# A change to a kernel

A Trainium2 kernel in raw Bass. Each change is traced through the code before it is run; then its result is given, and at the end why.

## The inputs

From the reference program:

~~~python
D_MODEL = 2048
BATCH = 1
SEQ = 256
DEPTH = 1
HYENA_WIDTH = 1024
HYENA_ORDER = 2
HYENA_EMB = 33
HYENA_FILTER_HIDDEN = 64
HYENA_FAST_DECAY = 0.3
HYENA_SLOW_DECAY = 1.5
HYENA_TARGET = 1e-2
MLSTM_WIDTH = 1024
MLSTM_HEADS = 4
MLSTM_HEAD_DIM = MLSTM_WIDTH // MLSTM_HEADS
MLSTM_CHUNK = 128
N_MLSTM_GATES = 4 * MLSTM_HEADS
SHORT_CONV = 3
SHORT_CONV_CH = 3 * HYENA_WIDTH + 2 * MLSTM_WIDTH
IN_COLS = SHORT_CONV_CH + 2 * MLSTM_WIDTH + N_MLSTM_GATES + 2 * D_MODEL
FFN_HIDDEN = -(-8 * D_MODEL // (3 * 256)) * 256
RMS_EPS = 1e-6
GLA_HEADS = 4
GLA_DK = D_MODEL // 16
GLA_DV = D_MODEL // 8
GLA_GATE_RANK = 16
GLA_GATE_TAU = 16.0
GLA_CHUNK = 64
CONV_WIDTH = 4
NSA_HEADS = 8
NSA_KV_HEADS = 2
NSA_GROUP = NSA_HEADS // NSA_KV_HEADS
NSA_HEAD_DIM = 128
CMP_BLOCK = 32
CMP_STRIDE = 16
CMP_HIDDEN = 128
SEL_BLOCK = 64
SEL_TOPK = 16
WINDOW = 512
Q_BLOCK = 128
D_FF = -(-8 * D_MODEL // (3 * 256)) * 256
EPS = 1e-6
NEG = -1e30
GLA_QK = GLA_HEADS * GLA_DK
def setup_inputs(seed=0):
    out = dict(first_inputs(seed))
    for name, value in second_inputs(seed + 1).items():
        if name != "x":
            out[name + "_2"] = value
    return out
def setup_inputs(seed=0):
    import zlib
    import numpy as np
    out = dict(_drawn_inputs(seed))
    spreads = {}
    factors = {'filt_freq1': 2.897,
     'attn_norm_g_2': 4.616,
     'gla_gate_w2_2': 3.555,
     'gla_gate_b_2': 171.818,
     'gla_norm_g_2': 6.566,
     'nsa_q_norm_g_2': 8.0,
     'nsa_kc_norm_g_2': 200.0,
     'nsa_ks_norm_g_2': 25.232,
     'nsa_kw_norm_g_2': 23.407,
     'cmp_k_pos_2': 8.0,
     'cmp_v_pos_2': 21.688,
     'ffn_norm_g_2': 13.413}
    for name, (base, spread) in spreads.items():
        noise = np.random.default_rng([zlib.crc32(name.encode()), seed]).standard_normal(out[name].shape)
        drawn = base * np.exp(spread * noise) if base else spread * noise
        out[name] = jnp.asarray(drawn.astype(out[name].dtype))
    for name, factor in factors.items():
        out[name] = (out[name] * factor).astype(out[name].dtype)
    return out
~~~

## The kernel

This version passes the check below. Parts that the changes do not touch are left out, as marked.

~~~python
from contextlib import ExitStack
import math
import numpy as np
import concourse.bass as bass
from concourse import mybir
F32 = mybir.dt.float32
# ... lines 7 to 12 stand in the diff
T = 256
KB = 1024
NEG = -1.0e30
EPS = 1e-6
RU = 16
SU = 8
NRAW = 3
NSPL = 4
AHEAD = 4
VECS = {}
def vec_layout():
    n = 0
    for name, k in (("norm1", 16), ("norm2", 16), ("normf", 16), ("attn", 16), ("ffn", 16),
                    ("cw0", 40), ("cw1", 40), ("cw2", 40), ("cb", 40), ("hb", 16),
                    ("gw0", 16), ("gw1", 16), ("gw2", 16), ("gw3", 16), ("gb", 4), ("gng", 2),
# ... lines 28 to 33 left out
class Signal:
    def __init__(self, sem):
        self.sem, self.n, self.at, self.counted = sem, 0, {}, None
    def restart(self):
        self.n, self.at, self.counted = 0, {}, self.at
    def mark(self, *steps):
        self.n += 1
        for s in steps:
            s = s if isinstance(s, tuple) else (s,)
            assert s not in self.at, s
            self.at[s] = self.n
        return self.sem, 1
    def done(self, *step):
        if self.counted is None:
            return self.sem, 1
        return self.sem, self.counted[step]
# ... lines 50 to 66 left out
class Walk:
# ... lines 68 to 72 left out
    def tiles(self, n):
        for k in range(n):
            yield k
            self.i += 1
            self.passed.update(self.marks.get(self.i, ()))
            self.due += self.rate
            while self.due >= 1.0:
                self.due -= 1.0
                next(self.side, None)
    def rest(self):
        for _ in self.side:
            pass
        self.rate = 0.0
def build(nc, A, out):
    with ExitStack() as ctx:
        def sem(name):
            return ctx.enter_context(nc.semaphore(name))
        wt, m, hy, ml, gl, ns = stages = [
            Stage(sem, n) for n in ("weights", "main", "hyena", "mlstm", "gla", "nsa")]
# ... lines 92 to 98 stand in the diff
        def at(name, shape, dt, off):
            return nc.alloc_sbuf_tensor_at(name, shape, dt, offset=off)
        def bump(name, shape, dt=F32):
            t = at(name, shape, dt, cur[0])
            cur[0] += (int(np.prod(shape[1:])) * 4 + 31) // 32 * 32
            return t
        RAW = bump("RAW", [128, NRAW, RU * 128])
        WH = bump("WH", [128, NSPL, SU * 128], F32R)
# ... lines 107 to 112 left out
        TM = bump("TM", [128, 4, T])
# ... lines 114 to 122 left out
        X = at("X", [128, 2, 2048], F32, xt_off)
        arena = cur[0]
        limit = nc.sbuf_usable_end
        def ar(name, shape, kb, dt=F32):
            off = arena + int(kb * KB)
            assert off + int(np.prod(shape[1:])) * 4 <= limit, name
            return at(name, shape, dt, off)
# ... lines 130 to 132 left out
        def sb(turn):
            return PB[3 + turn % 5]
        def vec(name, j=0, p=128):
            n, k = VECS[name]
            assert j < k
            return VEC[0:p, n + j:n + j + 1]
        SIG = TM[:, :, :].rearrange("p a n -> p (a n)").rearrange("p (h n) -> p h n", h=2)
        def f32(ap):
# ... lines 141 to 146 stand in the diff
            return VY[:, j % 4, :] if j >= 8 else (GQ if j < 4 else GK)[:, j % 4, :]
        def flat(x):
            return x.rearrange("p a n -> p (a n)")
        def flat4(x):
            return x.rearrange("p a b n -> p (a b n)")
        DF = ar("DF", [128, 2, 2, 128], 0)
        DG = ar("DG", [128, 2, 2, 128], 2)
# ... lines 154 to 179 left out
        QK = at("QK", [128, 16, T], F32, xt_off)
# ... lines 181 to 189 left out
        GTT = ar("GTT", [128, 4, 4], 84.25)
        EMT = ar("EMT", [128, 4, 4], 84.5)
        DEN = ar("DEN", [128, 2, 4], 84.75)
        YBH = ar("YBH", [128, 8, T], 0, F32R)
        YBL = ar("YBL", [128, 8, T], 85, F32R)
        MXH = ar("MXH", [128, 16, T], 8, F32R)
        MXL = ar("MXL", [128, 16, T], 44, F32R)
# ... lines 197 to 202 stand in the diff
        OG = ar("OG", [128, 2, 1024], 16)
        GG = ar("GG", [128, 4, T], 24)
        GB = ar("GB", [128, 4, T], 28)
        GE = [ar("GE0", [128, 4, T], 32), ar("GE1", [128, 4, T], 36), GG, ar("GE3", [128, 4, T], 76)]
        GP = ar("GP", [128, 2, 1024], 0)
        OS = ar("OS", [128, 4, 2], 87)
        OR = ar("OR", [128, 4, 2], 87.125)
# ... lines 210 to 212 left out
        LM = at("LM", [128, 7, 128], U8, arena + 46 * KB)
# ... lines 214 to 268 left out
        def low_half(u):
            return (wt.pool if u % 2 and u > 7 else wt.dve).done("wl", u)
        NT = {}
        count = 0
        for name, n in (("a", 20), ("vt", 4), ("o", 4), ("ga", 16), ("gb", 16), ("wo", 8),
                        ("gu1", 44), ("dn1", 8), ("c0", 2), ("lr", 1), ("c1", 2), ("og", 4), ("v", 4),
                        ("kc", 2), ("ks", 2), ("cmp0", 1), ("nq0", 2), ("cmp1", 1), ("vs", 2), ("nq1", 2), ("mg", 8), ("mn", 8), ("gu2", 44), ("dn2", 8)):
# ... lines 276 to 329 left out
        def sync(e):
            w = Walk()
            def raw(n):
# ... lines 333 to 335 left out
                if n >= NRAW:
                    p = n - NRAW
                    if order[p][0] == "w_cmp":
                        e.wait_ge(*wt.pe.done("cmp", p))
# ... lines 340 to 343 left out
            def tiles(n):
                for k in w.tiles(n):
                    if w.i % RU == 1:
                        raw(w.i // RU + NRAW + 1)
                    yield k
            def run(n):
                for _ in tiles(n):
                    pass
            def filter_loads(q):
# ... lines 353 to 355 left out
                e.dma_start(WIN[:, :, :, :], A["win"][qt]).then_inc(landed["win"], 16)
                if q:
                    e.wait_ge(*hy.dve.done("w3l", q - 1))
                e.dma_start(W3[:, :, :], A["filt_w3"][:, o, :, qt * 256:(qt + 1) * 256]).then_inc(landed["w3"], 16)
# ... lines 360 to 370 left out
            def mlstm():
                e.wait_ge(*hy.dve.done("end"))
                e.dma_start(MSK[:, :, :, :], A["mmask"]).then_inc(landed["mmask"], 16)
                e.dma_start(SEL[:, :, :], A["sel4"]).then_inc(landed["sel4"], 16)
# ... lines 375 to 389 left out
            run(2 * 16)
# ... lines 391 to 398 left out
            run(54 * 16)
            w.rest()
            w.beside(mlstm(), 2.115)
            run(16 * 24)
            w.rest()
            e.wait_ge(*ml.dve.done("end"))
            e.wait_ge(*ml.pe.done("end"))
            for g in range(4):
# ... lines 407 to 415 stand in the diff
            e.wait_ge(*wt.pe.done("nt", NT["dn1"] + 7))
            e.dma_start(LM4[:, :, :], A["lmask"]).then_inc(landed["lmask"], 16)
            e.dma_start(RST[:, :], A["reset"]).then_inc(landed["reset"], 16)
            e.dma_start(GW2[:, :], A["gla_gate_w2"]).then_inc(landed["gw2"], 16)
            e.dma_start(AM[:, :], A["amask"]).then_inc(landed["amask"], 16)
            e.dma_start(POS[:, :, :], A["posT"]).then_inc(landed["pos"], 16)
            e.dma_start(CW2[:, :, :], A["cmp_w2"]).then_inc(landed["cw2"], 16)
            e.dma_start(SUM4[:, :], A["sum4"]).then_inc(landed["sum4"], 16)
            e.dma_start(CM[:, :, :, :], A["cmask"]).then_inc(landed["cmask"], 16)
            run(9 * 16)
            w.marks = second_marks(w.i)
            w.beside(second(w, other_levels(), other_outputs(), other_compression(), other_heads(w)), 1.3)
            for name, j, first, of in SECOND:
# ... lines 429 to 435 stand in the diff
                    e.wait_ge(*m.dve.done("x", "dn2", g, h))
                    e.dma_start(out[:, h, columns(g)], X[:, h, columns(g)]).then_inc(stored, 16)
            e.wait_ge(stored, 128)
        def tensor(e):
            w = Walk()
            def side_free(turn):
                for s in (m.act, m.dve, hy.act, hy.dve, ml.act, ml.dve, gl.act, gl.dve, ns.act, ns.dve):
# ... lines 443 to 453 left out
            def ntile(o, hi, lo, ks, steps, ready=None, hooks={}):
                for n in w.tiles(len(ks)):
# ... lines 456 to 462 left out
                    if r == 0:
                        e.wait_ge(*wt.act.done("wh", u))
# ... lines 465 to 469 left out
                    if last or end:
                        t.then_inc(*wt.pe.mark(*(steps if last else ()), *([("unit", u)] if end else ())))
            def tile_row(nt, n=16, ready=None, hooks={}):
                main_free(nt)
                ntile(mb(nt)[:, 0:T], HNH, HNL, range(n), [("nt", nt)], ready, hooks)
            def group(nt, hi, lo, K, ready=None, hooks={}, banks=None, part=None):
                first, count = part or (0, 4 * K)
                for n in w.tiles(count):
# ... lines 478 to 488 left out
                    for r in range(2):
# ... lines 490 to 492 left out
                        if h == 0 and (r == 0 or u == 0):
                            e.wait_ge(*wt.act.done("wh", u, *([r] if u == 0 else [])))
                        e.matmul(o, hi[:, k, x], WH[:, s, c], start=k == 0, stop=False)
                        e.matmul(o, lo[:, k, x], WH[:, s, c], start=False, stop=False)
                        if h == 0 and (r == 0 or u == 0):
                            e.wait_ge(*(wt.dve.done("wl", 0, r) if u == 0 else low_half(u)))
                        t = e.matmul(o, hi[:, k, x], WL[:, s, c], start=False, stop=k == K - 1)
                    steps = ([("nt", nt + h)] if k == K - 1 else []) + ([("unit", u)] if h else [])
                    if steps:
                        t.then_inc(*wt.pe.mark(*steps))
# ... lines 503 to 513 left out
            def turn_x(stage, step, g):
                turn(("hn", stage), X, g, lambda h: e.wait_ge(*m.dve.done(*step, g, h)))
            def turn_projected(g):
                if g == 0:
                    e.wait_ge(landed["ident"], 16)
                turn(("pr",), SIG, g, lambda h: e.wait_ge(*m.act.done("pr", g, h)))
# ... lines 520 to 531 left out
            def turn_hidden(stage, j):
                turn(("z", stage), SIG, j, lambda h: e.wait_ge(*m.dve.done("z", stage, j, h)))
# ... lines 534 to 632 left out
            def mlstm():
# ... lines 634 to 662 left out
                for h in range(4):
# ... lines 664 to 666 left out
                    if h == 0:
                        e.wait_ge(landed["sel4"], 16)
# ... lines 669 to 693 left out
            def levels():
                bz = [wide_bank("z", 0), wide_bank("z", 1)]
                e.wait_ge(*m.act.done("lr"))
                e.wait_ge(landed["gw2"], 16)
# ... lines 698 to 781 left out
            def compression():
# ... lines 783 to 785 left out
                e.wait_ge(landed["sum4"], 16)
# ... lines 787 to 792 left out
                e.wait_ge(landed["cw2"], 16)
# ... lines 794 to 853 left out
            for g in range(14):
# ... lines 855 to 864 left out
                group(NT["a"] + 2 * g, HNH, HNL, 16, None if g else hn_ready(0), hooks, banks)
            w.rest()
            w.beside(mlstm(), 2.115)
            for g in range(4):
                nt = NT["ga"] + 4 * g
# ... lines 870 to 875 left out
            for g in range(4):
                nt = NT["gb"] + 4 * g
# ... lines 878 to 884 left out
                e.wait_ge(*m.dve.done("mx", k // 4, k % 4 // 2))
            for g in range(4):
                group(NT["wo"] + 2 * g, MXH, MXL, 16, None if g else mixed_ready,
                      {16: lambda: turn_x(1, ("x", "wo"), g - 1) if g else turn_mix(3)})
            def ffn(stage, before, gu, dn):
                def hidden_ready(k):
                    e.wait_ge(*m.act.done("hd", stage, k // 4, k % 4 // 2))
                    e.wait_ge(*m.dve.done("hd", stage, k // 4, k % 4 // 2))
# ... lines 893 to 899 stand in the diff
                    if g == 0:
                        hook = lambda: turn_hidden(stage, 10)
                    elif stage == 1:
                        hook = lambda: turn_x(2, ("xn",), g - 1)
                    group(NT[dn] + 2 * g, HDH, HDL, 44, None if g else hidden_ready, {16: hook} if hook else {})
            ffn(1, "wo", "gu1", "dn1")
            def tokens_in_rows():
                b = wide_bank("rstd")
# ... lines 908 to 911 left out
            def turn_group(name, g=0):
                turn((name,), SIG, g, lambda h: e.wait_ge(*m.act.done(name, g, h)))
            def turn_keys():
                turn(("ks",), SIG, 0, lambda h: e.wait_ge(*m.dve.done("ks")))
# ... lines 916 to 930 left out
            group(NT["c0"], HNH, HNL, 16, hn_ready(2), {32: lambda: turn_x(2, ("xn",), 3)})
            tile_row(NT["lr"], 16, None, {2: tokens_in_rows, 8: lambda: turn_group("cg", 0)})
            group(NT["c1"], HNH, HNL, 16)
            w.marks = second_marks(w.i)
            w.beside(second(w, levels(), outputs(), compression(), heads()), 1.3)
            for name, j, first, of in SECOND:
                if name == "og":
                    group(NT["og"] + 2 * j, HNH, HNL, 16, None,
                          {} if j else {8: lambda: turn_group("cg", 1), 32: gates_turned})
                elif name == "v":
                    group(NT["v"] + 2 * j, HNH, HNL, 16, None,
                          {8: lambda: turn_group("vg", 0), 32: lambda: v_turned(0)} if j else {})
                elif name == "kc":
                    group(NT["kc"], HNH, HNL, 16, None, {8: lambda: turn_group("vg", 1), 32: lambda: v_turned(1)})
                elif name == "ks":
                    group(NT["ks"], HNH, HNL, 16, None, {8: lambda: turn_group("kc")})
                elif name == "cmp":
                    nt = NT[f"cmp{j}"]
# ... lines 949 to 951 left out
                    for l in w.tiles(of):
# ... lines 953 to 959 left out
                        if r == RU - 1:
                            t.then_inc(*wt.pe.mark(("cmp", p), *([("nt", nt)] if l == 31 else [])))
                elif name == "nq":
                    group(NT[f"nq{j}"], HNH, HNL, 16, None, {} if j else {24: turn_keys}, None, (first, of))
                elif name == "vs":
                    group(NT["vs"], HNH, HNL, 16, None, {8: lambda: turn_group("nq", 0)})
                else:
# ... lines 967 to 969 left out
                    group(NT["mg"] + 2 * j, MGH, MGL, 8, None, {} if j else {8: lambda: turn_group("nq", 1)})
            w.rest()
            def heads_ready(k):
                e.wait_ge(*ns.act.done("mn", k))
                e.wait_ge(*ns.dve.done("mn", k))
# ... lines 975 to 978 left out
        def scalar(e):
            w = Walk()
            def high(u):
# ... lines 982 to 985 left out
                if same_slot_before(u) >= 0:
                    e.wait_ge(*wt.pe.done("unit", same_slot_before(u)))
                e.activation(WH[:, u % NSPL, :], RAW[:, n % NRAW, half * SU * 128:(half + 1) * SU * 128],
                             ACT.Copy).then_inc(*wt.act.mark(("wh", u)))
            def tiles(n):
                for k in w.tiles(n):
                    if w.i % SU == 0:
                        u = w.i // SU
                        if u == 0:
                            high(2)
                        high(u + NSPL - 1)
                    yield k
            def run(n):
                for _ in tiles(n):
                    pass
            def normed(stage, k, gain, x, scale=True):
                e.activation(HNH[:, k, :], x, ACT.Copy, scale=vec(gain, k)).then_inc(*m.act.mark(("hn", stage, k)))
# ... lines 1003 to 1015 left out
            def filter_high(q):
                e.wait_ge(landed["w3"], 16 * (q + 1))
                if q:
                    e.wait_ge(*hy.pe.done("fw", q - 1, 1))
                e.activation(flat(W3H[:, :, :]), flat(W3[:, :, :]), ACT.Copy).then_inc(*hy.act.mark(("w3h", q)))
            def gated_high(blk):
                for ct in range(2):
                    j = 2 * (blk - 4) + ct
                    e.wait_ge(*hy.dve.done("z2", j))
                    e.activation(YAH[:, j, :], X2[:, j, :], ACT.Copy).then_inc(*hy.act.mark(("ya", j)))
            def hyena():
# ... lines 1027 to 1034 left out
                e.activation(HS[:, :], H2[:, :], ACT.Copy).then_inc(*hy.act.mark("hs"))
                yield from idle(6)
                for blk in range(8):
# ... lines 1038 to 1043 left out
                    e.activation(flat4(UT[:, :, :, :]), bank("turned", blk)[:, :],
                                 ACT.Copy).then_inc(*hy.act.mark(("ut", blk), frees("turned", blk)))
                    for c in range(2):
# ... lines 1047 to 1049 left out
                        e.activation(flat(KT[:, c, :, :]), bank("kt", blk, c)[:, :],
                                     ACT.Copy).then_inc(*hy.act.mark(("kt", blk, c), frees("kt", blk, c)))
# ... lines 1052 to 1055 left out
                    e.activation(flat(KT[:, 0, :, :]), bank("bu", blk, 0)[:, :],
                                 ACT.Copy).then_inc(*hy.act.mark(("bu0", blk), frees("bu", blk, 0)))
# ... lines 1058 to 1064 left out
            def mlstm():
# ... lines 1066 to 1068 left out
                e.activation(fpre, bank("gf")[0:4, :], ACT.Copy).then_inc(*ml.act.mark("f", frees("gf")))
# ... lines 1070 to 1079 left out
                def turned(h):
# ... lines 1081 to 1083 left out
                    e.activation(flat(YBH[:, 2 * h:2 * h + 2, :]), bank("yb", h)[:, :],
                                 ACT.Copy).then_inc(*ml.act.mark(("yb", h)))
# ... lines 1086 to 1107 left out
            def levels():
# ... lines 1109 to 1136 left out
                e.activation(flat(PT2[:, :, :]), bank("level", 7, 0)[:, :],
                             ACT.Copy).then_inc(*gl.act.mark("pt2", frees("level", 7, 0)))
                yield
            def outputs():
# ... lines 1141 to 1163 left out
                for h in range(4):
                    e.wait_ge(*gl.dve.done("z", h))
                    for c in range(2):
                        z = GP[:, c, 256 * h:256 * h + 256]
                        e.activation(z, z, ACT.Copy, scale=OR[:, h, c:c + 1]).then_inc(
# ... lines 1169 to 1182 left out
            def heads():
                for h in range(11):
# ... lines 1185 to 1188 left out
                    if h >= 3:
# ... lines 1190 to 1193 left out
                        e.activation(MNH[:, j, :], bank("values", j)[:, 0:T], ACT.Copy).then_inc(*ns.act.mark(("mn", j)))
                    if 2 <= h < 10:
# ... lines 1196 to 1199 left out
                        e.activation(PTS[:, j % 2, 1, :], bank("p", j, 1)[:, 0:384],
                                     ACT.Copy).then_inc(*ns.act.mark(("pts", j), frees("p", j, 1)))
# ... lines 1202 to 1220 left out
                    if h in (2, 6):
                        g = h // 4
                        for q in (2 * g, 2 * g + 1):
                            e.wait_ge(*ns.pe.done("pct", q))
                            e.activation(PCT[0:15, 2 * q:2 * q + 2, :, :].rearrange("p a b n -> p (a b n)"),
                                         bank("pct", q)[0:15, :], ACT.Copy).then_inc(
# ... lines 1227 to 1229 left out
            e.activation(EPSC[:, 2:3], ONES[:, 0:1], ACT.Copy, scale=ONES[:, 0:1]).then_inc(*m.act.mark())
            e.wait_ge(landed["vec"], 16)
            for k in range(2):
# ... lines 1233 to 1236 left out
                e.activation(WH[:, 0, r], RAW[:, 0, r], ACT.Copy).then_inc(*wt.act.mark(("wh", 0, k), *([("wh", 0)] if k else [])))
# ... lines 1238 to 1245 left out
            def projected(g):
                for h in range(2):
                    nt = NT["a"] + 2 * g + h
                    e.wait_ge(*wt.pe.done("nt", nt))
# ... lines 1250 to 1290 left out
            for g in range(2):
                for k in tiles(64):
                    if g == 0:
                        short_conv(9, k)
                for h in range(2):
                    nt = NT["vt"] + 2 * g + h
                    e.wait_ge(*wt.pe.done("nt", nt))
                    e.wait_ge(*m.dve.done("rtok", 0))
                    e.activation(VT[:, h, 2 * g:2 * g + 2, 0:256],
                                 mb(nt)[:, 0:512].rearrange("p (a n) -> p a n", a=2), ACT.Copy,
                                 scale=RTOK[:, h:h + 1]).then_inc(*m.act.mark(("vt", g, h), ("free", nt)))
            for g in range(2):
                run(64)
                for h in range(2):
                    nt = NT["o"] + 2 * g + h
                    e.wait_ge(*wt.pe.done("nt", nt))
# ... lines 1307 to 1310 left out
            def branch_gate(name, g, h):
                nt = NT[name] + 4 * g + h
                e.wait_ge(*wt.pe.done("nt", nt))
                if g:
                    e.wait_ge(*m.dve.done("mix1" if name == "ga" else "mix", g - 1, h))
                e.activation(SIG[:, h, :], mb(nt)[:, 0:512], ACT.Sigmoid, scale=RTOK[:, h:h + 1]).then_inc(
                    *m.act.mark(("gate", name, g, h), ("free", nt)))
            def mixed(g):
                if g == 0:
                    e.wait_ge(*wt.pe.done("nt", NT["ga"] + 15))
                    e.wait_ge(*ml.dve.done("end"))
                for q in range(2):
                    e.wait_ge(*m.pe.done("mx", g, q))
                    k = 4 * g + 2 * q
                    e.activation(flat(MXH[:, k:k + 2, :]), bank("mx", g, q)[:, :], ACT.Copy).then_inc(
                        *m.act.mark(("mx", g, q)))
            def normed_turned(stage, gain, g):
                for q in range(2):
                    e.wait_ge(*m.pe.done("hn", stage, g, q))
                    for i in range(2):
                        normed(stage, 4 * g + 2 * q + i, gain, bank("hn", stage, g, q)[:, 256 * i:256 * i + 256])
            def token_squares(stage, step, g, kind=0):
                for h in range(2):
                    e.wait_ge(*m.dve.done(*step, g, h))
                    e.activation(SIG[:, h, :], X[:, h, columns(g)], ACT.Square,
                                 accum_out=SSQ[:, kind, h, g:g + 1]).then_inc(*m.act.mark(("sq", stage, kind, g, h)))
# ... lines 1337 to 1340 left out
            def after(n, at, *steps):
                for k in tiles(n):
                    if k == at:
                        for step in steps:
                            step()
            for g in range(4):
                run(64)
# ... lines 1348 to 1351 left out
                run(32)
            w.rest()
            for g in range(4):
                after(64, 18, *([lambda: mixed(g - 1)] if g else []))
                for h in range(2):
                    if g == 0:
                        e.wait_ge(*m.dve.done("mix1", 3, h))
                    branch_gate("gb", g, h)
                run(32)
            for g in range(4):
                if g == 1:
                    e.wait_ge(*wt.pe.done("nt", NT["gb"] + 13))
# ... lines 1364 to 1372 stand in the diff
                        e.activation(flat(HDH[:, k:k + 2, :]), bank("z", stage, j, q)[:, :], ACT.Copy).then_inc(
# ... lines 1374 to 1385 stand in the diff
                        nt = NT[gu] + 4 * j + h
                        e.wait_ge(*wt.pe.done("nt", nt))
                        if j == 0:
# ... lines 1389 to 1395 stand in the diff
                    if stage == 1:
                        token_squares(2, ("x", dn), g)
            def two_norms(g):
                if g == 0:
                    e.wait_ge(*wt.pe.done("nt", NT["gu1"] + 43))
                normed_turned(2, "attn", g)
                token_squares(2, ("xn",), g, 1)
            ffn(1, "wo", "norm2", "gu1", "dn1")
            def evicted(name, nt, g=0, last=None):
                for h in range(2):
                    e.wait_ge(*wt.pe.done("nt", nt + h))
                    if last:
                        e.wait_ge(*m.pe.done(*last, 1))
                    e.activation(SIG[:, h, :], mb(nt + h)[:, 0:512], ACT.Copy, scale=RTOK[:, h:h + 1]).then_inc(
                        *m.act.mark((name, g, h), ("free", nt + h)))
            def conv_first(name, g, q):
                e.wait_ge(*m.pe.done(name, g, q))
                for i in range(2):
# ... lines 1414 to 1416 left out
                    e.activation(conv4_to(j), bank(name, g, q)[:, 256 * i:256 * i + 256], ACT.Copy,
# ... lines 1418 to 1422 left out
            def head_squares(h, to):
                e.wait_ge(*m.act.prev())
                for i in range(4):
                    x = slice(128 * i, 128 * i + 128)
                    e.activation(JUNK[:, x], SIG[:, h, x], ACT.Square,
# ... lines 1428 to 1446 left out
            def keys_taken(q):
                e.wait_ge(*m.pe.done("ks", 0, q))
                e.wait_ge(*m.dve.done("gkq"))
                e.activation(flat(NKS[:, q, :, :]), bank("ks", 0, q)[:, :], ACT.Copy, scale=GKQ[:, q:q + 1]).then_inc(
                    *m.act.mark(("nks", q), frees("ks", 0, q)))
            for k in tiles(64):
# ... lines 1453 to 1462 left out
                if k == 57:
                    e.wait_ge(*m.dve.done("rstd", 2))
                    for h in range(2):
                        e.activation(ST[:, h, 0:128], ONES[:, :], ACT.Copy, scale=RTOK[:, h:h + 1]).then_inc(
# ... lines 1467 to 1472 left out
            for k in tiles(64):
                if k == 5:
                    e.wait_ge(*m.dve.done("lr"))
                    e.activation(LR[:, :], LRS[0:16, :], ACT.Copy).then_inc(*m.act.mark("lr"))
# ... lines 1477 to 1482 left out
            for name, j, first, of in SECOND:
# ... lines 1484 to 1505 left out
                if name == "og":
                    for h in range(2):
                        e.wait_ge(*wt.pe.done("nt", nt + 2 * j + h))
# ... lines 1509 to 1518 left out
                if name == "vs":
                    for h in range(2):
                        e.wait_ge(*wt.pe.done("nt", nt + h))
                        e.activation(NVT[:, :, h, :], mb(nt + h)[:, 0:512].rearrange("p (a n) -> p a n", a=2),
                                     ACT.Copy, scale=RTOK[:, h:h + 1]).then_inc(
                                         *m.act.mark(("vs", h), ("free", nt + h)))
                if name == "cmp" and first:
                    e.wait_ge(*wt.pe.done("nt", nt))
                    e.activation(HIDT[:, j, :], mb(nt)[:, 0:128], ACT.Copy).then_inc(*m.act.mark(("hidt", j), ("free", nt)))
            w.rest()
            for g in range(4):
                if g == 1:
                    e.wait_ge(*wt.pe.done("nt", NT["nq1"] + 1))
# ... lines 1532 to 1534 left out
        def vector(e):
            w = Walk()
            def low(u):
# ... lines 1538 to 1540 left out
                e.wait_ge(*wt.act.done("wh", u))
                e.tensor_tensor(WL[:, u % NSPL, :], RAW[:, n % NRAW, half * SU * 128:(half + 1) * SU * 128],
                                f32(WH[:, u % NSPL, :]), ALU.subtract).then_inc(*wt.dve.mark(("wl", u)))
            def tiles(n):
                for k in w.tiles(n):
                    if w.i % SU == 1:
                        u = w.i // SU
                        if u == 0:
                            low(2)
                        low(u + NSPL - 1)
                    yield k
            def run(n):
                for _ in tiles(n):
                    pass
            def normed(stage, k, gain, x):
                e.wait_ge(*m.act.done("hn", stage, k))
                e.scalar_tensor_tensor(out=HNL[:, k, :], in0=x, scalar=vec(gain, k), in1=f32(HNH[:, k, :]),
                                       op0=ALU.mult, op1=ALU.subtract).then_inc(*m.dve.mark(("hn", stage, k)))
# ... lines 1559 to 1571 left out
            def scaled(nt, dst, steps):
                e.wait_ge(*wt.pe.done("nt", nt))
# ... lines 1574 to 1585 left out
                    e.scalar_tensor_tensor(out=y[:, 0:T - 1], in0=b[:, 256 * i + 1:256 * i + T], scalar=vec("cw2", j),
                                           in1=y[:, 0:T - 1], op0=ALU.mult, op1=ALU.add).then_inc(
                                               *m.dve.mark(("conv", j), *([frees("pr", g, q)] if i else [])))
            def filters(q):
                for c in range(2):
                    e.wait_ge(*hy.pe.done("fw", q, c))
                    if c == 0:
                        e.wait_ge(landed["win"], 16 * (q + 1))
# ... lines 1594 to 1599 left out
            def hyena():
# ... lines 1601 to 1605 left out
                def reduced(i):
# ... lines 1607 to 1614 left out
                    e.tensor_scalar(k, k, magic, None, ALU.subtract).then_inc(*d.mark())
# ... lines 1616 to 1621 left out
                def filter_low(q):
# ... lines 1623 to 1625 left out
                    e.tensor_tensor(flat(W3L[:, :, :]), flat(W3[:, :, :]), f32(flat(W3H[:, :, :])),
                                    ALU.subtract).then_inc(*d.mark(("w3l", q)))
# ... lines 1628 to 1649 left out
                def gated_low(blk):
                    for j in (2 * blk - 8, 2 * blk - 7):
                        e.wait_ge(*hy.act.done("ya", j))
                        e.tensor_tensor(YAL[:, j, :], X2[:, j, :], f32(YAH[:, j, :]), ALU.subtract).then_inc(
# ... lines 1654 to 1661 left out
                e.tensor_tensor(HS[64:128, :], H2[64:128, :], f32(HS[64:128, :]), ALU.subtract).then_inc(*d.mark("hs"))
# ... lines 1663 to 1667 left out
                for blk in range(8):
# ... lines 1669 to 1699 left out
                    e.tensor_tensor(Y[:, :, 1, :], M1[:, :, 0, :], M1[:, :, 1, :], ALU.subtract).then_inc(
# ... lines 1701 to 1712 left out
            def mlstm():
# ... lines 1714 to 1725 left out
                e.scalar_tensor_tensor(out=fl[0], in0=fl[3], scalar=0.0, in1=fl[0], op0=ALU.min,
                                       op1=ALU.subtract).then_inc(*d.mark())
# ... lines 1728 to 1735 left out
                e.tensor_tensor(fl[2], bank("gi")[0:4, :], fl[1], ALU.subtract).then_inc(*d.mark(frees("gi")))
# ... lines 1737 to 1780 left out
                def turned(h):
                    e.wait_ge(*ml.act.done("yb", h))
                    e.tensor_tensor(flat(YBL[:, 2 * h:2 * h + 2, :]), bank("yb", h)[:, :],
                                    f32(flat(YBH[:, 2 * h:2 * h + 2, :])), ALU.subtract).then_inc(
                                        *d.mark(("yb", h), frees("yb", h), *(["end"] if h == 3 else [])))
                for h in range(4):
# ... lines 1787 to 1789 left out
                    if h == 0:
                        e.wait_ge(landed["mmask"], 16)
# ... lines 1792 to 1821 left out
            def levels():
# ... lines 1823 to 1834 left out
                e.scalar_tensor_tensor(out=flat(GG[:, :, :]), in0=flat(GG[:, :, :]), scalar=0.0,
                                       in1=flat(GE[0][:, :, :]), op0=ALU.min, op1=ALU.subtract).then_inc(*d.mark())
                e.wait_ge(*d.prev())
                e.wait_ge(landed["reset"], 16)
# ... lines 1839 to 1848 left out
                def before(lv):
# ... lines 1850 to 1853 left out
                    if lv < 7:
# ... lines 1855 to 1857 left out
                        e.tensor_tensor(x[:, :, 0, :], end, g[:, :, 0, :], ALU.subtract).then_inc(*d.mark(("a", lv)))
                        return
                    e.tensor_tensor(GT7[:, :], GB[:, :, 63], GB[:, :, 127], ALU.add).then_inc(*d.mark())
                    e.tensor_tensor(ge[:, :, 64:128], GB[:, :, 127:128].broadcast_to([128, 4, 64]), GB[:, :, 64:128],
                                    ALU.subtract).then_inc(*d.mark())
                    e.wait_ge(*d.prev())
                    e.tensor_tensor(ge[:, :, 0:64], GT7[:, :].unsqueeze(2).broadcast_to([128, 4, 64]), GB[:, :, 0:64],
                                    ALU.subtract).then_inc(*d.mark(("a", lv)))
# ... lines 1866 to 1894 left out
            def outputs():
# ... lines 1896 to 1905 left out
                def turned(h):
                    e.wait_ge(*gl.act.done("mg", h))
                    for v in range(2):
                        j = 2 * h + v
                        e.scalar_tensor_tensor(out=MGL[:, j, :], in0=bank("mg", h)[:, v * T:(v + 1) * T],
                                               scalar=vec("gng", v), in1=f32(MGH[:, j, :]), op0=ALU.mult,
                                               op1=ALU.subtract).then_inc(*d.mark(*(
# ... lines 1913 to 1946 left out
            def values(h):
                e.wait_ge(*ns.act.done("mn", h))
                e.tensor_tensor(MNL[:, h, :], bank("values", h)[:, 0:T], f32(MNH[:, h, :]), ALU.subtract).then_inc(
# ... lines 1950 to 1952 left out
            def compressed(g):
# ... lines 1954 to 1959 left out
                if g == 0:
                    e.wait_ge(landed["cmask"], 16)
# ... lines 1962 to 1969 left out
                e.tensor_tensor(pc, pc, sma[:, :, 0:1].broadcast_to([128, 8, 15]),
                                ALU.subtract).then_inc(*ns.dve.mark(("cx", g)))
# ... lines 1972 to 1998 left out
            def heads():
                d = ns.dve
                for h in range(11):
# ... lines 2002 to 2013 left out
                    if h < 8:
                        if h >= 3:
                            e.wait_ge(*ns.pe.done("turned", h - 3, 1))
                        if h == 0:
                            e.wait_ge(landed["amask"], 16)
# ... lines 2019 to 2052 left out
            for k in range(2):
                r = slice(512 * k, 512 * k + 512)
                normed(0, k, "norm1", XT[:, k, :])
                e.wait_ge(*wt.act.done("wh", 0, k))
                e.tensor_tensor(WL[:, 0, r], RAW[:, 0, r], f32(WH[:, 0, r]), ALU.subtract).then_inc(
# ... lines 2058 to 2080 left out
            for k in tiles(16 * 16):
# ... lines 2082 to 2085 left out
            def after(n, at, *steps):
                for k in tiles(n):
                    if k == at:
                        for step in steps:
                            step()
            def lows(dst, name, done, g):
                for q in range(2):
                    k = 4 * g + 2 * q
                    e.wait_ge(*m.act.done(*done, g, q))
                    e.tensor_tensor(flat(dst[0][:, k:k + 2, :]), bank(*name, g, q)[:, :], f32(flat(dst[1][:, k:k + 2, :])),
                                    ALU.subtract).then_inc(*m.dve.mark((*done, g, q), frees(*name, g, q)))
            def mixed(g):
                lows((MXL, MXH), ("mx",), ("mx",), g)
            def normed_turned(stage, gain, g):
                for q in range(2):
                    for i in range(2):
                        k, b = 4 * g + 2 * q + i, bank("hn", stage, g, q)[:, 256 * i:256 * i + 256]
                        if i == 0:
                            e.wait_ge(*m.act.done("hn", stage, k + 1))
                        e.scalar_tensor_tensor(out=HNL[:, k, :], in0=b, scalar=vec(gain, k), in1=f32(HNH[:, k, :]),
                                               op0=ALU.mult, op1=ALU.subtract).then_inc(
                                                   *m.dve.mark(("hn", stage, k), *([frees("hn", stage, g, q)] if i else [])))
            def residual(name, g):
                for h in range(2):
                    nt = NT[name] + 2 * g + h
                    e.wait_ge(*wt.pe.done("nt", nt))
# ... lines 2112 to 2118 left out
            for g in range(4):
                run(64)
                run(32)
                if g == 0:
                    e.wait_ge(*hy.dve.done("end"))
                for h in range(2):
                    nt = NT["ga"] + 4 * g + 2 + h
                    e.wait_ge(*wt.pe.done("nt", nt))
                    e.wait_ge(*m.act.done("gate", "ga", g, h))
                    e.tensor_tensor(MIX[:, h, columns(g)], SIG[:, h, :], mb(nt)[:, 0:512], ALU.mult).then_inc(
                        *m.dve.mark(("free", nt), ("mix1", g, h)))
            w.rest()
            for g in range(4):
                after(64, 22, *([lambda: mixed(g - 1)] if g else []))
                run(32)
                for h in range(2):
                    nt = NT["gb"] + 4 * g + 2 + h
                    e.wait_ge(*wt.pe.done("nt", nt))
                    e.wait_ge(*m.act.done("gate", "gb", g, h))
                    e.tensor_tensor(SIG[:, h, :], SIG[:, h, :], mb(nt)[:, 0:512], ALU.mult).then_inc(
                        *m.dve.mark(("free", nt)))
                    e.wait_ge(*m.dve.prev())
                    e.tensor_tensor(MIX[:, h, columns(g)], SIG[:, h, :], MIX[:, h, columns(g)], ALU.add).then_inc(
                        *m.dve.mark(("mix", g, h)))
            for g in range(4):
                after(64, 22, (lambda: normed_turned(1, "norm2", g - 1)) if g else (lambda: mixed(3)))
                e.wait_ge(landed[f"xx{g}"], 16)
                residual("wo", g)
# ... lines 2147 to 2162 stand in the diff
                        e.wait_ge(*m.act.done("silu", stage, j, h))
                        e.scalar_tensor_tensor(out=SIG[:, h, :], in0=mb(nt)[:, 0:512], scalar=RTOK[:, h:h + 1],
                                               in1=SIG[:, h, :], op0=ALU.mult, op1=ALU.mult).then_inc(
                                                   *m.dve.mark(("z", stage, j, h), ("free", nt)))
                for g in range(4):
                    after(4 * 44, 22, *([lambda: hidden(10)] if g == 0 else [lambda: normed_turned(2, "attn", g - 1)]
                                        if stage == 1 else []))
                    residual(dn, g)
                    if stage == 1:
                        e.wait_ge(landed[f"gain{g % 2}"], 16 * (g // 2 + 1))
# ... lines 2173 to 2190 left out
            e.wait_ge(landed["lmask"], 16)
            e.tensor_copy(LM[:, :, :], LM4[:, :, :]).then_inc(*m.dve.mark("lm"))
            for k in tiles(64):
                if k == 38:
                    normed_turned(2, "attn", 3)
# ... lines 2196 to 2210 left out
                if k == 60:
                    for i, gain in enumerate(("ksg", "kwg", "kcg")):
                        e.tensor_tensor(GKQ[:, i:i + 1], vec(gain), vec("qg"), ALU.mult).then_inc(
                            *m.dve.mark(*(["gkq"] if i == 2 else [])))
            for k in tiles(16):
# ... lines 2216 to 2220 left out
            for k in tiles(64):
                if k == 1:
                    scaled(NT["lr"], LRS[:, :], ["lr", ("free", NT["lr"])])
# ... lines 2224 to 2232 left out
            def blocks(x):
                e.wait_ge(*m.pe.done("kc", 0, x))
                if x == 0:
                    e.wait_ge(landed["pos"], 16)
                    e.wait_ge(*gl.pe.done("level", 7))
                    e.memset(CB[:, :, :, 30:32], 0.0).then_inc(*m.dve.mark())
                for g in range(2):
                    win = bank("kc", 0, x)[:, 256 * g:256 * g + 256].rearrange("p (n l) -> p l n", l=16)
# ... lines 2241 to 2266 left out
            for name, j, first, of in SECOND:
# ... lines 2268 to 2292 left out
                if name == "mg":
                    for h in range(2):
                        nt = NT["mg"] + 2 * j + h
                        e.wait_ge(*wt.pe.done("nt", nt))
# ... lines 2297 to 2304 left out
        def gpsimd(e):
            w = Walk()
            def low(u):
# ... lines 2308 to 2310 left out
                e.wait_ge(*wt.act.done("wh", u))
                e.tensor_tensor(WL[:, u % NSPL, :], RAW[:, n % NRAW, half * SU * 128:(half + 1) * SU * 128],
                                f32(WH[:, u % NSPL, :]), ALU.subtract).then_inc(*wt.pool.mark(("wl", u)))
            def tiles(n):
                for k in w.tiles(n):
                    if w.i % SU == 1:
                        low(w.i // SU + NSPL - 1)
                    yield k
            def run(n):
                for _ in tiles(n):
                    pass
# ... lines 2322 to 2328 left out
            def spectra(q):
                for c in range(2):
# ... lines 2331 to 2334 left out
                    e.tensor_tensor(HSD[:, 1, c, :], FW[:, c, 1, :], FW[:, c, 0, :], ALU.subtract).then_inc(
                        *hy.pool.mark(*([("hsd", q)] if c else [])))
            def hyena():
# ... lines 2338 to 2341 left out
                for blk in range(8):
# ... lines 2343 to 2349 left out
                    e.tensor_tensor(flat(KS[:, 1, :, :]), a, b, ALU.subtract).then_inc(*hy.pool.mark(("ks", blk)))
# ... lines 2351 to 2358 left out
                    e.tensor_tensor(flat(UP[:, 1, :, :]), a, b, ALU.subtract).then_inc(*hy.pool.mark(("z", blk)))
# ... lines 2360 to 2362 left out
            def levels():
                yield
                yield
                def after(lv):
# ... lines 2367 to 2378 left out
                    e.tensor_tensor(x[:, :, 1, :], g[:, :, 1, :], g[:, :, 0, v - 1:v].broadcast_to([128, 512 // v, v]),
                                    ALU.subtract).then_inc(*gl.pool.mark(("a", lv)))
# ... lines 2381 to 2428 left out
        for stage in stages:
# ... lines 2430 to 2436 left out
def tiles(w, kt=None):
    K, N = w.shape
    t = w.reshape(K // 128, 128, N // 128, 128).transpose(2, 0, 1, 3)
    return t.reshape(-1, 128, 128)
# ... lines 2441 to 2452 left out
def consts():
# ... lines 2454 to 2470 left out
    win = np.exp((-tl * np.abs(d)[None, :]).astype(f)).astype(np.float32)
# ... lines 2472 to 2508 left out
    c["sum4"] = np.tile(np.eye(32, dtype=np.float32), (4, 1))
# ... lines 2510 to 2585 left out
~~~

## The check

Each version is built for the chip and then run in the instruction-level simulator with its race detector on. The run must end, and the outputs must be finite and agree with the reference within bounds. A version can fail by a data race, a semaphore race, a deadlock, NaN or inf, wrong values, a read of memory that it has not written, or a refusal by the build. The simulator fills memory that was never written with NaN and refuses most reads of bytes that still belong to an earlier tile.

## Change 1, to the kernel above

~~~diff
--- before.py
+++ after.py
@@ -7,6 +7,7 @@
 F32R = mybir.dt.float32r
 I32 = mybir.dt.int32
 U8 = mybir.dt.uint8
+U16 = mybir.dt.uint16
 ALU = mybir.AluOpType
 ACT = mybir.ActivationFunctionType
 AX = mybir.AxisListType
@@ -92,7 +93,7 @@
         raw_landed = [sem(f"raw_landed{i}") for i in range(NRAW)]
         landed = {n: sem(f"{n}_landed") for n in (
             "vec", "x0", "x1", "x2", "x3", "x4", "x5", "x6", "x7", "x8", "raw0", "raw1", "wg", "xx0", "xx1", "xx2", "xx3", "gain0", "gain1", "ident", "df", "dg", "zt", "fw1", "fw2",
-            "win", "w3", "mmask", "sel4", "lmask", "reset", "gw2", "amask", "pos", "cw2", "cmask", "sum4")}
+            "win", "w3", "mmask", "sel4", "lmask", "reset", "gw2", "planes", "amask", "pos", "cw2", "cmask", "sum4")}
         stored = sem("stored")
         base = (nc.sbuf_base + 511) // 512 * 512
         cur = [base]
@@ -141,6 +142,8 @@
             return ap.bitcast(F32)
         def columns(g):
             return slice(512 * g, 512 * g + 512)
+        def planes_landed(stage, j):
+            return landed["planes"], 32 * (j + 1 + (10 if stage == 3 else 0))
         def conv_to(j):
             return QK[:, j - 24, :] if j >= 24 else (V, X1, X2)[j // 8][:, j % 8, :]
         def conv4_to(j):
@@ -197,6 +200,9 @@
         HDH = ar("HDH", [128, 44, T], 0, F32R)
         HDL = ar("HDL", [128, 44, T], 44, F32R)
         GNF = ar("GNF", [128, 2, 512], 88)
+        ZP = at("ZP", [128, 2, 2, 512], U16, arena + 88 * KB)
+        ZTP = at("ZTP", [128, 11, 8, T], U16, arena)
+        ZF = ar("ZF", [128, 44, T], 44)
         GQ = ar("GQ", [128, 4, T], 0)
         GK = ar("GK", [128, 4, T], 4)
         VTG = ar("VTG", [128, 2, 1024], 8)
@@ -407,9 +413,23 @@
                 e.dma_start(X[:, :, columns(g)], A["x"][:, :, columns(g)]).then_inc(landed[f"xx{g}"], 16)
             run(16 * 24)
             run(16 * 16)
-            run(22 * 64)
+            def turned_by_dma(stage, j, before):
+                if j == 0:
+                    e.wait_ge(*wt.pe.done("nt", NT[before] + 7))
+                for h in range(2):
+                    e.wait_ge(*m.act.done("planes", stage, j, h))
+                    e.dma_start(ZTP[:, j, :, h * 128:h * 128 + 128], ZP[:, h, :, :].rearrange("p s n -> p (s n)"),
+                                transpose=True).then_inc(landed["planes"], 16)
+            def gate_up(stage, before):
+                for j in range(11):
+                    for k in tiles(128):
+                        if j and k == 28:
+                            turned_by_dma(stage, j - 1, before)
+            gate_up(1, "wo")
             for g in range(4):
-                if g >= 2:
+                if g < 2:
+                    e.wait_ge(*planes_landed(1, 9))
+                else:
                     e.wait_ge(*m.dve.done("xn", g - 2, 1))
                 e.dma_start(GNF[:, g % 2, :], A["normf"][:, columns(g)]).then_inc(landed[f"gain{g % 2}"], 16)
                 run(4 * 44)
@@ -429,7 +449,7 @@
                 run(of)
             w.rest()
             run(16 * 8)
-            run(22 * 64)
+            gate_up(3, "mn")
             for g in range(4):
                 run(4 * 44)
                 for h in range(2):
@@ -893,7 +913,7 @@
                 for j in range(11):
                     nt = NT[gu] + 4 * j
                     group(nt, HNH, HNL, 16, None if j else hn_ready(stage),
-                          {16: lambda: turn_hidden(stage, j - 1) if j else turn_x(stage, ("x", before), 3)})
+                          {} if j else {16: lambda: turn_x(stage, ("x", before), 3)})
                     group(nt + 2, HNH, HNL, 16)
                 for g in range(4):
                     hook = None
@@ -1364,9 +1384,27 @@
                 after(64, 18, *([lambda: normed_turned(1, "norm2", g - 1),
                                  lambda: token_squares(1, ("x", "wo"), g - 1)] if g else [lambda: mixed(3)]))
             def ffn(stage, before, gain, gu, dn):
+                def planes(j, h):
+                    e.wait_ge(*m.dve.done("z", stage, j, h))
+                    if j and h == 0:
+                        e.wait_ge(*planes_landed(stage, j - 1))
+                    e.activation(ZP[:, h, :, :], SIG[:, h, :].bitcast(U16).rearrange("p (n s) -> p s n", s=2),
+                                 ACT.Copy).then_inc(*m.act.mark(("planes", stage, j, h)))
+                def joined(j, q):
+                    if q == 0:
+                        e.wait_ge(*planes_landed(stage, j))
+                        if j == 0:
+                            e.wait_ge(*wt.pe.done("nt", NT[before] + 7))
+                    k = 4 * j + 2 * q
+                    e.activation(flat(ZF[:, k:k + 2, :]).bitcast(U16).rearrange("p (n s) -> p s n", s=2),
+                                 ZTP[:, j, :, :].rearrange("p (s k) n -> p s k n", s=2)[:, :, 2 * q:2 * q + 2, :].rearrange(
+                                     "p s k n -> p s (k n)"), ACT.Copy).then_inc(*m.act.mark(("joined", stage, j, q)))
+                def rounded(j):
+                    e.wait_ge(*m.act.done("joined", stage, j, 1))
+                    k = 4 * j
+                    e.activation(flat(HDH[:, k:k + 4, :]), flat(ZF[:, k:k + 4, :]), ACT.Copy).then_inc(
+                        *m.act.mark(("hd", stage, j, 0), ("hd", stage, j, 1)))
                 def hidden(j):
-                    if j == 0:
-                        e.wait_ge(*wt.pe.done("nt", NT[before] + 7))
                     for q in range(2):
                         e.wait_ge(*m.pe.done("z", stage, j, q))
                         k = 4 * j + 2 * q
@@ -1374,12 +1412,11 @@
                             *m.act.mark(("hd", stage, j, q)))
                 for j in range(11):
                     for k in tiles(64):
-                        if k == 18:
-                            if j:
-                                hidden(j - 1)
-                            else:
-                                normed_turned(stage, gain, 3)
-                                token_squares(stage, ("x", before), 3)
+                        if k == 18 and j == 0:
+                            normed_turned(stage, gain, 3)
+                            token_squares(stage, ("x", before), 3)
+                        if j and k in (6, 14):
+                            planes(j - 1, (k - 6) // 8)
                         if k == 40 and j == 0:
                             token_root(stage)
                     for h in range(2):
@@ -1389,7 +1426,11 @@
                             e.wait_ge(*m.dve.done("rstd", stage))
                         e.activation(SIG[:, h, :], mb(nt)[:, 0:512], ACT.Silu, scale=RTOK[:, h:h + 1]).then_inc(
                             *m.act.mark(("silu", stage, j, h), ("free", nt)))
-                    run(64)
+                    for k in tiles(64):
+                        if j and k in (6, 14):
+                            joined(j - 1, (k - 6) // 8)
+                        if j and k == 22:
+                            rounded(j - 1)
                 for g in range(4):
                     after(4 * 44, 18, *([lambda: hidden(10)] if g == 0 else [lambda: two_norms(g - 1)]
                                         if stage == 1 else []))
@@ -2147,16 +2188,20 @@
             def ffn(stage, gain, gu, dn):
                 def hidden(j):
                     lows((HDL, HDH), ("z", stage), ("hd", stage), j)
+                def remainder(j):
+                    k = 4 * j
+                    e.wait_ge(*m.act.done("hd", stage, j, 1))
+                    e.tensor_tensor(flat(HDL[:, k:k + 4, :]), flat(ZF[:, k:k + 4, :]), f32(flat(HDH[:, k:k + 4, :])),
+                                    ALU.subtract).then_inc(*m.dve.mark(("hd", stage, j, 0), ("hd", stage, j, 1)))
                 for j in range(11):
                     for k in tiles(64):
-                        if k == 22:
-                            if j:
-                                hidden(j - 1)
-                            else:
-                                normed_turned(stage, gain, 3)
+                        if k == 22 and j == 0:
+                            normed_turned(stage, gain, 3)
                         if k == 44 and j == 0:
                             token_rstd(stage)
-                    run(64)
+                    for k in tiles(64):
+                        if j and k == 34:
+                            remainder(j - 1)
                     for h in range(2):
                         nt = NT[gu] + 4 * j + 2 + h
                         e.wait_ge(*wt.pe.done("nt", nt))
~~~

### Trace

1. The hunks in order.
 - `U16` is added.
 - Semaphore `planes_landed` is added.
 - `planes_landed(stage, j)` gives the value 32·(j+1), plus 320 for stage 3.
 - `ZP`, `ZTP` and `ZF` are laid over the arena.
 - Sync gets `turned_by_dma` and `gate_up`, plus a wait before the first two `GNF` loads.
 - Stage 3 uses `gate_up(3, "mn")`.
 - PE loses `turn_hidden` for j = 0..9.
 - ACT gets `planes`, `joined` and `rounded`, and `hidden` stays only for j = 10.
 - DVE gets `remainder`, and `hidden` stays only for j = 10.

2. Bytes. `ZP` is 2·2·512·2 = 4096 bytes at 88 KB, exactly the bytes of `GNF`. `ZTP` is 11·8·256·2 = 45056 bytes at 0, exactly `HDH`, and slice j of both is 4 KiB at 4j KB. `ZF` is 45056 bytes at 44 KB, exactly `HDL`. The highest byte is 92 KB, and `YBL` already ends at 93 KB, so nothing grows.

3. Indices. `planes` reads `SIG[:, h, :]` (512 floats) as 1024 half-words, "p (n s) -> p s n", giving [128,2,512], the shape of `ZP[:, h]`. The DMA source is [128,1024] and the target is `ZTP[:, j, :, h*128:h*128+128]`, [128,8,128]. With block b = 4s + kk, partition p receives feature kk·128+p of token h·128+t. `joined` splits (s k) with s=2, takes k = 2q..2q+1, merges (k n) to 512, and writes [128,2,512] into `ZF` rows 4j+2q and 4j+2q+1 as interleaved halves. Halves return to the positions they left, and the feature order matches that of `HDH[:, 4j+kk]`. How the builder folds a 3-D target of a transpose is not in the lines printed; the block order is the natural one.

4. Do half-words survive `ACT.Copy`? ScalarE computes in fp32. A uint16 value up to 65535 lies below 2^24, so integer to fp32 to integer is exact. All operands are in SBUF, so the PSUM narrow-write rule does not apply.

5. Is the transpose legal? The Trainium skill's DMA page asks for the HWDGE path, an SBUF target, 2-byte elements, a partition count in multiples of 16 and 32-byte alignment. It is issued by `e` of sync; the type is U16, there are 128 partitions, and target offsets step by 256 bytes. Its corruption warning concerns transposes on different streams. Both of these are on SP, and no other transpose DMA is printed. The element names listed there are bf16 and fp16; uint16 has the same width.

6. Semaphore values. In stage 1, j=0, two DMAs add 16 each. ACT waits in `joined(0,0)` for 32, the full total of both, so no partial mix can satisfy it. The j=1 DMAs need `planes(1,h)`, which ACT issues after that wait. At j=5 the target is 192, and at j=9 it is 320. Stage 3 starts at 32·11 = 352, after 320, and ends at 672. Two transfers share the counter, but never across rounds, so the sharing hazard on the DMA page does not arise. Sync's own wait for `planes_landed(1, 9)` is also on a full total.

7. Reuse of `ZP`. `planes(1,0)` waits for `planes_landed(stage, 0)` before overwriting, and h=1 follows on ACT. `GNF` loads g=0,1 wait for 320, when all reads of `ZP` are complete; g=2,3 wait for `xn`. At stage 3, `planes(0,h)` waits for DVE `z`, which follows DVE's stage 1 use of `GNF`. The `z` wait also depends on gu tiles, after wo or mn on PE, so old PE readers such as those of `YBL` are finished.

8. Reuse of `SIG`. `silu(j,h)` overwrites it at the end of the first 64 tiles of trip j. `planes(j-1,0)` and `planes(j-1,1)` read it at k=6 and 14 of the same trip on ACT, after `m.dve.done("z", ...)`; `silu(j,h)` waits for `wt.pe.done("nt", nt)`, which PE marks after waiting for `wh` increments that ACT issues after those reads. The PE read that formerly guarded it is gone for these j. For j=10, `hidden(10)` still waits for PE before `token_squares` rewrites it.

9. Reuse of the arena. The DMA into `ZTP[:, 0]` waits for `NT[before] + 7`, so MXH or the stage 3 operands are consumed. It also waits for `planes`, which places it after ACT's and DVE's earlier work. `joined(0,0)` repeats the PE wait before `ZF` at 44 KB. `rounded(j)` writes `HDH` over `ZTP[:, j]` and waits for `joined(j,1)`, later than `joined(j,0)` on ACT, so both reads of those bytes and both writes of `ZF` are complete. The DMA of j+1 touches the next 4 KiB only. `remainder(j)` waits for `hd`, reads `ZF` and writes `HDL` in place, element on element, in one type width. That closes the in-place question.

10. PE consumption. `hidden_ready` waits for `hd` on ACT and DVE with indices (k//4, 0 or 1). `rounded` and `remainder` each mark both names with one increment, and j=10 is marked by `hidden` and `lows`. All 11 blocks exist. The old wait in `hidden` for j==0 moved to `joined`.

11. Could sync block in a cycle? Let trip j start at raw block B. At k=1 sync issues raw B+4, and at k=17 raw B+5, the latter needing block B+2 consumed. ACT casts B+2's last half, unit 2B+5, at k=16, and the low half follows at k=17 on DVE or pool. At k=28 sync waits for `planes(j-1,1)`, issued by ACT at k=14, earlier than what k=17 needed. ACT's next needs are B+3 at k=24, already issued, then B+4 at k=40 and B+5 at k=56, both issued before 28. `joined` at 64+6 needs the DMA from k=28, which depends on nothing later on ACT. `remainder` at 64+34 follows `rounded` at 64+22. Trip 10 transposes block 9, and no trip is left over. No cycle appears.

12. Removed side turns. Twenty `z` turns per stage vanish, along with their `frees`. The turn numbering and the rest of `side_free` are left out. If numbers are assigned on use, nothing dangles. If they are fixed, 20 is a multiple of 5 and z10 keeps its banks. Earlier `hn` readers precede DVE `z` of j=10, which `turn_hidden(stage, 10)` awaits. Either way the printed order protects the bank.

13. Weighing. No unordered access, count mismatch or cycle was found. The riskiest new access is the DMA transpose into `ZTP` with its 3-D target, and the rewriting of those bytes by `rounded`. The latter is closed by `e.wait_ge(*m.act.done("joined", stage, j, 1))`. The remaining doubts are builder acceptance of this transpose form and the unseen turn bookkeeping. The forecast is a pass.

Verdict before the run: it passes the check (chance of passing: 75 in 100).

### Result

The version passed the check. It also gave the right result on a Trainium2 chip.

## Why change 1 passed

A near version read memory that it had not written, or went out of bounds:

~~~text
RuntimeError: Attempt to read data for sbuf tensor ZF_118 (id: 75) accessed memory that's potentially conflicting with
  - ZFP_117 (line 101, 
~~~

From that version to this one:

~~~diff
--- before.py
+++ after.py
@@ -203,5 +203,4 @@
         ZP = at("ZP", [128, 2, 2, 512], U16, arena + 88 * KB)
         ZTP = at("ZTP", [128, 11, 8, T], U16, arena)
-        ZFP = at("ZFP", [128, 11, 4 * T, 2], U16, arena + 44 * KB)
         ZF = ar("ZF", [128, 44, T], 44)
         GQ = ar("GQ", [128, 4, T], 0)
@@ -1397,5 +1396,6 @@
                         if j == 0:
                             e.wait_ge(*wt.pe.done("nt", NT[before] + 7))
-                    e.activation(ZFP[:, j, 2 * q * T:2 * q * T + 2 * T, :].rearrange("p n s -> p s n"),
+                    k = 4 * j + 2 * q
+                    e.activation(flat(ZF[:, k:k + 2, :]).bitcast(U16).rearrange("p (n s) -> p s n", s=2),
                                  ZTP[:, j, :, :].rearrange("p (s k) n -> p s k n", s=2)[:, :, 2 * q:2 * q + 2, :].rearrange(
                                      "p s k n -> p s (k n)"), ACT.Copy).then_inc(*m.act.mark(("joined", stage, j, q)))
~~~

The easiest place to break is the reuse of the 44 KB region, where transposed half-words become floats again. `joined` writes them through `flat(ZF[:, k:k + 2, :]).bitcast(U16).rearrange("p (n s) -> p s n", s=2)`, so the bytes are written as part of `ZF`, the tensor that `rounded` and `remainder` then read.

The near version wrote the same byte range through `ZFP`, a separate U16 tensor at `arena + 44 * KB`, while `ZF` stood at 44 as F32. Its run stopped at a read of `ZF_118`, whose bytes were potentially conflicting with `ZFP_117`: written under one name and read under another. The reader is likely `rounded`, the first instruction to read `ZF`; the message does not name it.

The rule comes from the message and the stated check, which refuses most reads of bytes still belonging to an earlier tile.

`ZTP` meets the same rule: the DMA writes it and `joined` reads it under that name. `HDH` takes the bytes over by a write in `rounded`, ordered by `e.wait_ge(*m.act.done("joined", stage, j, 1))`. Values hold because a U16 copy is exact in fp32, and because `planes_landed` waits for the full 32 of each round.

The trace in hindsight. The forecast was right. Steps 3, 4, 6 and 9 carry it: layout, exact halves, full semaphore totals and ordered reuse. Step 9 cites the `joined` wait but never asks under which tensor name the `ZF` bytes are written, the point on which the near version failed.

Step 6 is false in "ends at 672": only blocks 0 to 9 are transposed in each stage, so the last stage 3 target is 32·(9+1+10) = 640, which equals the total of all the increments. A wait for 672 would never end, but no wait asks for it, so the forecast stands. Step 11's "the latter needing block B+2 consumed" recounts right: at k=17 `w.i // RU` is B+1, so raw B+5 is loaded and, with `NRAW` 3, needs block B+2.

Steps 3 and 12 left doors open: the builder's handling of the 3-D transpose target, and the unseen turn bookkeeping. The pass settles both for this kernel, and the correct chip result supports the transpose layout there.

To carry over. When a change writes a region in one element type and reads it in another, check that both accesses go through the same tensor, by a bitcast view, and not through two tensors laid over the same bytes.
